# A change to a kernel

A Trainium2 kernel in raw Bass. Each change is traced through the code before it is run; then its result is given, and at the end why.

## The inputs

From the reference program:

~~~python
D_MODEL = 1024
BATCH = 1
SEQ = 512
DEPTH = 1
GRID_W = 64
MIX_WIDTH = D_MODEL
NA_HEADS = 8
NA_WIDTH = MIX_WIDTH // 2
NA_HEAD_DIM = NA_WIDTH // NA_HEADS
NA_WIN_ROWS = 8
NA_WIN_COLS = 16
HG_HEADS = 4
HG_WIDTH = MIX_WIDTH // 4
HG_VAL_DIM = HG_WIDTH // HG_HEADS
HG_KEY_DIM = 64
HG_KWIDTH = HG_HEADS * HG_KEY_DIM
HG_CHUNK = 64
MEM_TOKENS = 256
MEM_HEADS = 4
MEM_WIDTH = MIX_WIDTH // 4
MEM_HEAD_DIM = MEM_WIDTH // MEM_HEADS
IN_SPLITS = (NA_WIDTH, NA_WIDTH, NA_WIDTH,
             HG_KWIDTH, HG_KWIDTH, HG_KWIDTH,
             HG_WIDTH, HG_WIDTH,
             MEM_WIDTH)
IN_WIDTH = sum(IN_SPLITS)
PEER_HEADS = 8
PEER_NKEYS = 128
PEER_TOPK = 16
PEER_QDIM = 256
N_EXPERTS = PEER_NKEYS * PEER_NKEYS
PEER_BLOCK = 128
RMS_EPS = 1e-6
kernel_name = 'hybrid_natten_hgrn2_memxattn_peer_encoder'
_drawn_inputs = setup_inputs
def setup_inputs(seed: int = 0) -> dict:
    key = jax.random.key(seed)
    ks = jax.random.split(key, 16)
    nrm = lambda k, shape, scale: jax.random.normal(k, shape, jnp.float32) * scale
    return {
        'x': nrm(ks[0], (BATCH, SEQ, D_MODEL), 1.0),
        'mem': nrm(ks[1], (BATCH, MEM_TOKENS, D_MODEL), 1.0),
        'attn_norm_g': 1.0 + nrm(ks[2], (DEPTH, D_MODEL), 0.02),
        'w_in': nrm(ks[3], (DEPTH, D_MODEL, IN_WIDTH), D_MODEL ** -0.5),
        'na_rpb': nrm(ks[4], (DEPTH, NA_HEADS, 2 * NA_WIN_ROWS - 1, 2 * NA_WIN_COLS - 1), 0.1),
        'hg_lower_bound': nrm(ks[5], (2, DEPTH + 1, HG_KWIDTH), 0.1),
        'hg_out_norm_g': 1.0 + nrm(ks[6], (DEPTH, HG_WIDTH), 0.02),
        'mem_norm_g': 1.0 + nrm(ks[7], (DEPTH, D_MODEL), 0.02),
        'w_mem_kv': nrm(ks[8], (DEPTH, D_MODEL, 2 * MEM_WIDTH), D_MODEL ** -0.5),
        'w_out': nrm(ks[9], (DEPTH, MIX_WIDTH, D_MODEL), MIX_WIDTH ** -0.5),
        'ffn_norm_g': 1.0 + nrm(ks[10], (DEPTH, D_MODEL), 0.02),
        'peer_w_query': nrm(ks[11], (DEPTH, D_MODEL, PEER_HEADS * PEER_QDIM), D_MODEL ** -0.5),
        'peer_sub_keys': nrm(ks[12], (DEPTH, PEER_HEADS, 2, PEER_NKEYS, PEER_QDIM // 2), (PEER_QDIM // 2) ** -0.5),
        'peer_u': nrm(ks[13], (DEPTH, N_EXPERTS, D_MODEL), D_MODEL ** -0.5),
        'peer_v': nrm(ks[14], (DEPTH, N_EXPERTS, D_MODEL), 0.5),
        'final_norm_g': 1.0 + nrm(ks[15], (D_MODEL,), 0.02),
    }
def setup_inputs(seed=0):
    import zlib
    import numpy as np
    out = dict(_drawn_inputs(seed))
    spreads = {}
    factors = {'hg_out_norm_g': 13.135,
     'mem_norm_g': 5.814,
     'final_norm_g': 8.187,
     'na_rpb': 6.743,
     'ffn_norm_g': 3.519}
    for name, (base, spread) in spreads.items():
        noise = np.random.default_rng([zlib.crc32(name.encode()), seed]).standard_normal(out[name].shape)
        drawn = base * np.exp(spread * noise) if base else spread * noise
        out[name] = __import__('jax').numpy.asarray(drawn.astype(out[name].dtype))
    for name, factor in factors.items():
        out[name] = (out[name] * factor).astype(out[name].dtype)
    return out
~~~

## The kernel

This version passes the check below. Parts that the changes do not touch are left out, as marked.

~~~python
from contextlib import ExitStack
import numpy as np
import concourse.bass as bass
from concourse import mybir
F32 = mybir.dt.float32
F32R = mybir.dt.float32r
U32 = mybir.dt.uint32
ALU = mybir.AluOpType
ACT = mybir.ActivationFunctionType
AX = mybir.AxisListType
P = 128
T, D, MEM = 512, 1024, 256
NT, KD, MT = T // P, D // P, MEM // P
EPS = 1e-6
GRID_W = 64
ROWS = T // GRID_W
NA_HEADS, MEM_HEADS, HG_HEADS, HD = 8, 4, 4, 64
WIN = 16
MAXK = 3 * P
RING_SLOTS = 4
FILL_FIRST = 3
SCALE = float(HD) ** -0.5
CT_NAQ, CT_NAK, CT_NAV, CT_HGQ, CT_FF, CT_FB, CT_I, CT_G, CT_MQ = 0, 4, 8, 12, 14, 16, 18, 20, 22
LEVELS = 7
HPS = 2
PH, NKEYS, TOPK = 8, 128, 16
NEG = -3.0e38
# ... lines 28 to 37 stand in the diff
class Tally:
    def __init__(self, sem):
        self.sem, self.n = sem, 0
    def inc(self, ins):
        ins.then_inc(self.sem, 1)
        self.n += 1
        return self.n
def key_tiles(g):
# ... lines 46 to 83 left out
        kind, a, b, _ = job
# ... lines 85 to 107 left out
def build_mix(nc, dram, keep, psum):
# ... lines 109 to 113 left out
    HALVES = 3
# ... lines 115 to 117 left out
    with ExitStack() as ctx:
        def sb(name, shape, dt=F32):
            return ctx.enter_context(nc.sbuf_tensor(name, shape, dt))
        def sem(name):
            return ctx.enter_context(nc.semaphore(name))
# ... lines 123 to 131 left out
        w_hi = sb("w_hi1", [P, HALVES, KD // 2, P], F32R)
        w_lo = sb("w_lo1", [P, HALVES, KD // 2, P], F32R)
# ... lines 134 to 143 left out
        ss = sb("ss", [P, NT + MT])
# ... lines 145 to 172 left out
        s_sq, s_std, s_rstd, s_xn = sem("sumsq"), sem("std"), sem("rstd"), sem("xn_ready")
# ... lines 174 to 179 left out
        s_diag, s_osq, s_sil, s_fin = sem("diag"), sem("osq"), sem("sil"), sem("hg_fin")
        ev = {"act": act_ev, "dve": dve_ev}
        s_hhi, s_whi, s_wlo, s_half = sem("h_hi_r"), sem("w_hi_r"), sem("w_lo_r"), sem("half_used")
# ... lines 183 to 657 left out
def build_attention(nc, dram, keep, psum):
    PAIRS_NA, PAIRS = NA_HEADS // 2, (NA_HEADS + MEM_HEADS) // 2
    UNITS = PAIRS * 2 * NT
    NA_UNITS = PAIRS_NA * 2 * NT
    S_SLOTS, T_SLOTS, T_LAG, V_LAG = 5, 4, 4, 6
    with ExitStack() as ctx:
        def sb(name, shape, dt=F32):
            return ctx.enter_context(nc.sbuf_tensor(name, shape, dt))
        def sem(name):
            return ctx.enter_context(nc.semaphore(name))
        ident, x_sb, hg_out = keep["ident"], keep["x"], keep["hg_out"]
        h2hi, h2lo = keep["h2hi"], keep["h2lo"]
# ... lines 670 to 680 left out
        w_out = sb("w_out", [P, KD, D])
        h2 = keep["ring"][:, 0:NT * D].rearrange("p (n d) -> p n d", n=NT)
        ss = sb("ss2", [P, NT])
# ... lines 684 to 688 left out
        s_in, s_wo, s_u0 = sem("gain_in"), sem("wout_in"), sem("u_first_in")
        s_score, s_scaled, s_max, s_exp, s_inv, s_prob = (sem("score"), sem("scaled"), sem("nmax_ready"),
                                                          sem("exp_done"), sem("inv_ready"), sem("prob_ready"))
        s_turned, s_probT, s_pv, s_out, s_bm = (sem("turned"), sem("probT_ready"), sem("pv"), sem("mix_ready"),
                                                sem("bm_ready"))
        s_proj, s_x2, s_sq, s_std, s_rstd, s_h2 = (sem("proj"), sem("x2"), sem("sumsq2"), sem("std2_r"),
# ... lines 695 to 700 left out
        def width(u):
            return P * len(unit(u)[3])
        def rows(side):
            return slice(side * HD, side * HD + HD)
        @block.sync
        def _(sp):
            sp.dma_start(wmask[:], dram["window_masks"]).then_inc(s_mask, 16)
            sp.dma_start(x_sb[:], dram["x"].rearrange("(n p) d -> p n d", p=P)).then_inc(s_x, 16)
# ... lines 709 to 715 stand in the diff
                              ALU.add).then_inc(s_bm, 1)
        @block.gpsimd
        def _(pool):
            pool.wait_ge(s_bm, 1)
            masked_bias(pool, 1)
            for h in range(2, NA_HEADS):
                pool.wait_ge(s_scaled, NT * (h - 1))
                masked_bias(pool, h)
        def turned_h2(i, k):
            return psum[:, 4 + 2 * (i % 2) + k // 4, (k % 4) * P:(k % 4 + 1) * P]
        def h2_parts(eng, i):
            for k in range(KD):
                if k % 4 == 0 and eng is nc.scalar:
                    eng.wait_ge(s_hT, 2 * i + k // 4 + 1)
                src, c = turned_h2(i, k), slice(i * P, (i + 1) * P)
                if eng is nc.scalar:
                    eng.activation(h2hi[:, k, c], src, ACT.Identity, scale=gain[:, k:k + 1]).then_inc(s_hi, 1)
                else:
                    eng.wait_ge(s_hi, i * KD + (k // 4 + 1) * 4)
                    eng.scalar_tensor_tensor(h2lo[:, k, c], src, gain[:, k:k + 1], h2hi[:, k, c].bitcast(F32),
                                             ALU.mult, ALU.subtract).then_inc(s_lo, 1)
        @block.scalar
        def _(act):
            def exps(u):
                w = width(u)
                act.wait_ge(s_max, u + 1)
                act.activation(prob[:, u % S_SLOTS, 0:w], prob[:, u % S_SLOTS, 0:w], ACT.Exp, bias=nmax[:, u:u + 1],
                               accum_out=total[:, u:u + 1]).then_inc(s_exp, 1)
# ... lines 744 to 771 left out
        def _(dve):
# ... lines 773 to 775 left out
            def scaled_max(u):
# ... lines 777 to 781 left out
                dst = prob[:, u % S_SLOTS, 0:w]
# ... lines 783 to 832 left out
        def _(pe):
# ... lines 834 to 843 left out
            def turn(u):
# ... lines 845 to 850 left out
            def values(u):
# ... lines 852 to 883 left out
            for n in range(2 * NT):
                i, half = n // 2, slice((n % 2) * BANK, (n % 2) * BANK + BANK)
# ... lines 886 to 895 left out
def build_routing(nc, dram, keep, psum):
    HC = 2 * PH
    WSLOTS, SSLOTS = 3, 4
    with ExitStack() as ctx:
        def sb(name, shape, dt=F32):
            return ctx.enter_context(nc.sbuf_tensor(name, shape, dt))
        def sem(name):
            return ctx.enter_context(nc.semaphore(name))
        ident, chosen, acts = keep["ident"], keep["chosen"], keep["acts"]
        h2hi, h2lo, iota = keep["h2hi"], keep["h2lo"], keep["iota"]
        u_raw, u_hi, u_lo, gel = keep["u_raw"], keep["u_hi"], keep["u_lo"], keep["gel"]
        w_raw = sb("wq_raw", [P, WSLOTS, KD, P])
        w_hi = sb("wq_hi", [P, 2, KD, P], F32R)
        w_lo = sb("wq_lo", [P, 2, KD, P], F32R)
# ... lines 910 to 913 left out
        top_i = sb("top_i", [P, HC, NT, TOPK], U32)
# ... lines 915 to 917 left out
        place = sb("place", [P, PH, NT, TOPK], U32)
        place_ab = sb("place_ab", [P, 2, 2, NT, TOPK], U32)
# ... lines 920 to 926 left out
        s_whi, s_wlo = sem("wq_hi_r"), sem("wq_lo_r")
        s_u = [sem(f"u3_in{i}") for i in range(USLOTS)]
        s_uhi, s_ulo, s_act, s_gel = sem("u3_hi_r"), sem("u3_lo_r"), sem("act3_pe"), sem("gel3_r")
        s_ast = [sem("acts3_out0"), sem("acts3_out1")]
        s_q, s_qsb, s_s, s_ssb = sem("query_pe"), sem("query_sb"), sem("scores_pe"), sem("scores_sb")
        s_top, s_ab, s_eq, s_pick, s_red, s_cast = (sem("top_steps"), sem("ab_ready"), sem("eq_ready"),
                                                    sem("pick_ready"), sem("picked"), sem("top_cast"))
        s_gin, s_gexp, s_g, s_turn, s_out = (sem("gate_in"), sem("gate_exp"), sem("gate_steps"), sem("chosen_pe"),
                                             sem("chosen_sb"))
        block = ctx.enter_context(nc.Block())
        @block.sync
        def _(sp):
            for n in range(EARLY_ROUTING + 4):
                if n < HC:
                    if n >= WSLOTS:
                        sp.wait_ge(s_wlo, n - WSLOTS + 1)
# ... lines 943 to 949 stand in the diff
                    sp.dma_start(acts[m], gel[:, m % 2, :]).then_inc(s_ast[m % 2], 16)
            for i in range(2):
                sp.wait_ge(s_ast[i], 16 * (EARLY_ROUTING // 2))
            for i in range(USLOTS):
                sp.wait_ge(s_u[i], 16 * (EARLY_ROUTING // USLOTS))
        @block.scalar
        def _(act):
            def split_w(n):
# ... lines 958 to 960 left out
                act.copy(w_hi[:, n % 2, :, :], w_raw[:, n % WSLOTS, :, :]).then_inc(s_whi, 1)
            def split_u(n):
                if n >= USLOTS:
                    act.wait_ge(s_u[n % USLOTS], 16 * (n // USLOTS))
                if n >= 2:
                    act.wait_ge(s_act, n - 1)
                act.copy(u_hi[:, n % 2, :, :], u_raw[:, n % USLOTS, :, :]).then_inc(s_uhi, 1)
            act.dma_start(keysT[:], dram["sub_keys"]).then_inc(s_in, 16)
            act.dma_start(iota[:], dram["iota"]).then_inc(s_in, 16)
            split_u(0)
            split_u(1)
            split_w(0)
            split_w(1)
            for n in range(EARLY_ROUTING + 1):
                if n == EARLY_ROUTING:
# ... lines 976 to 1001 left out
        def key_numbers(eng, h):
            for c in range(2):
                dst = pick[:, h % 2, c, :, :].rearrange("p n (s a) -> p n s a", a=TOPK)
# ... lines 1005 to 1008 left out
        def rest_u(eng, n):
            if n >= 2:
                eng.wait_ge(s_act, n - 1)
            eng.wait_ge(s_uhi, n + 1)
            if n == 2:
                eng.wait_ge(s_ulo, 2)
            eng.tensor_tensor(u_lo[:, n % 2, :, :], u_raw[:, n % USLOTS, :, :], u_hi[:, n % 2, :, :].bitcast(F32),
                              ALU.subtract).then_inc(s_ulo, 1)
# ... lines 1017 to 1035 left out
        def _(dve):
# ... lines 1037 to 1064 left out
            for n in range(HC):
# ... lines 1066 to 1070 left out
                if n % 2:
# ... lines 1072 to 1087 left out
                    for c in range(2):
                        dst = pick[:, h % 2, c, :, :].rearrange("p n (s a) -> p n s a", a=TOPK)
# ... lines 1090 to 1106 left out
        def _(pe):
            for n in range(EARLY_ROUTING):
# ... lines 1109 to 1116 left out
                if n < HC:
                    pe.wait_ge(s_wlo, n + 1)
                    if n >= 2:
                        pe.wait_ge(s_qsb, n - 1)
                    for k in range(KD):
                        for a, b in ((w_hi, h2hi), (w_hi, h2lo), (w_lo, h2hi)):
                            last = pe.matmul(psum[:, n % 2, :], a[:, n % 2, k, :], b[:, k, :],
                                             start=(k == 0 and a is w_hi and b is h2hi), stop=(k == KD - 1 and a is w_lo))
                    last.then_inc(s_q, 1)
                if 1 <= n <= HC:
# ... lines 1127 to 1131 left out
                    for t in range(NT):
                        last = pe.matmul(psum[:, 2 + m % 2, t * P:(t + 1) * P], query[:, m % 2, t * P:(t + 1) * P],
# ... lines 1134 to 1136 left out
            for j in range(3):
                if j == 2:
                    pe.wait_ge(s_g, 3)
                for t in range(NT):
                    last = pe.transpose(psum[:, CHOSEN_BANKS[j], t * P:(t + 1) * P],
                                        found[:, j, t, :, :].rearrange("p h s -> p (h s)"), ident[:])
                last.then_inc(s_turn, 1)
def build_gates(nc, dram, keep, psum):
# ... lines 1145 to 1153 stand in the diff
        def sem(name):
# ... lines 1155 to 1160 stand in the diff
        s_hot_i, s_gated, s_hot_j = sem("hot_i_r"), sem("gated_r"), sem("hot_j_r")
        s_prod, s_moved = sem("gate_prod"), sem("gate_moved")
        s_st = keep["gates_out"]
# ... lines 1164 to 1169 stand in the diff
                eng.wait_ge(s, value)
        def over_chunks(eng, body):
            body(0)
            with eng.Fori(1, ITERS) as it:
# ... lines 1174 to 1206 stand in the diff
                                      ALU.is_equal).then_inc(ready, 1)
            def rest_u(turn, e):
                m = turn * USLOTS + e
                dve.wait_ge(s_act, m - 1)
# ... lines 1211 to 1226 stand in the diff
                for b in range(BATCHES):
# ... lines 1228 to 1234 stand in the diff
            def activations(turn, e):
                m = turn * USLOTS + e
                wait(pe, s_ulo, m - 1)
                wait(pe, s_gel, m - 1)
                for k in range(KD):
                    for a, b in ((u_hi, h2hi), (u_hi, h2lo), (u_lo, h2hi)):
                        last = pe.matmul(psum[:, 6 + e % 2, :], a[:, e % 2, k, :], b[:, k, :],
                                         start=(k == 0 and a is u_hi and b is h2hi), stop=(k == KD - 1 and a is u_lo))
                last.then_inc(s_act, 1)
            def body(it):
                for b in range(BATCHES):
                    batch = it * BATCHES + b
                    if b % 2 == 0:
                        activations(it, b // 2)
                    pe.wait_ge(s_gated, batch + 1)
                    pe.wait_ge(s_hot_j, batch + 1)
                    for q in range(QUADS):
                        wait(pe, s_moved, (batch - 1) * QUADS + q + 1)
                        for s in range(4):
                            last = pe.matmul(psum[:, q, s * P:(s + 1) * P], hot_j[:, b % 2, q * 4 + s, :],
# ... lines 1255 to 1260 stand in the diff
                m = turn * USLOTS + e
# ... lines 1262 to 1267 stand in the diff
                wait(act, s_ast[e % 2], (turn * (USLOTS // 2) + e // 2) * 16)
                act.activation(gel[:, e % 2, :], psum[:, 6 + e % 2, :], ACT.Gelu).then_inc(s_gel, 1)
            def body(it):
# ... lines 1271 to 1282 stand in the diff
                        act.wait_ge(s_prod, batch * QUADS + q + 1)
                        start = (b % HALF) * BATCH + q * 4
                        act.copy(chunk[:, half, :, start:start + 4],
                                 psum[:, q, :].rearrange("p (s i) -> p i s", s=4)).then_inc(s_moved, 1)
                    if b % HALF == HALF - 1:
                        act.wait_ge(s_moved, (batch + 1) * QUADS)
# ... lines 1289 to 1422 stand in the diff
                act.activation(std[:, i:i + 1], ss[:, i:i + 1], ACT.Sqrt, bias=eps[:, 0:1], scale=1.0 / D).then_inc(s_std, 1)
# ... lines 1424 to 1512 stand in the diff
    for lv in range(LEVELS):
        h = 64 >> lv
        out[:, lv] = (s // (2 * h) == t // (2 * h)) & (s // h != t // h)
    out[:, LEVELS] = s == t
    return out
def _window_masks():
    out = np.full((P, NT, 3, P), MASKED, np.float32)
    q = np.arange(P)
# ... lines 1521 to 1533 left out
def _columns(g):
    return g.reshape(-1, P).T
def build(nc, dram):
    gates = nc.dram_tensor("gates", [T // CHUNK, NKEYS, NKEYS, CHUNK], F32).ap()
    acts = nc.dram_tensor("acts", [EARLY, NKEYS, T], F32).ap()
    with ExitStack() as ctx:
        def sb(where, name, shape, dt=F32, side=None):
            return where.enter_context(nc.sbuf_tensor(name, shape, dt, side=side))
        psum = ctx.enter_context(nc.psum_tensor("psum", [P, BANKS, BANK], F32))
        keep = {"gates": gates, "acts": acts, "ident": sb(ctx, "ident", [P, P])}
        keep["gates_out"] = [ctx.enter_context(nc.semaphore(f"gates_out{i}")) for i in range(2)]
# ... lines 1545 to 1555 left out
            keep["h2hi"] = sb(ctx, "h2hi", [P, KD, T], F32R, side="right")
            keep["h2lo"] = sb(ctx, "h2lo", [P, KD, T], F32R, side="right")
            keep["u_raw"] = sb(ctx, "u_raw", [P, USLOTS, KD, P], side="right")
            build_attention(nc, dram, keep, psum)
        keep["iota"] = sb(ctx, "iota", [P, P])
        keep["u_hi"] = sb(ctx, "u_hi", [P, 2, KD, P], F32R)
        keep["u_lo"] = sb(ctx, "u_lo", [P, 2, KD, P], F32R)
        keep["gel"] = sb(ctx, "gel", [P, 2, T])
        with ExitStack() as routed:
            keep["chosen"] = sb(routed, "chosen", [P, 3, T])
# ... lines 1566 to 1568 left out
def kernel(x, mem, attn_norm_g, w_in, na_rpb, hg_lower_bound, hg_out_norm_g, mem_norm_g, w_mem_kv, w_out,
# ... lines 1570 to 1592 left out
    dram = {k[3:]: nc.dram_tensor(k, v.shape, F32, kind="ExternalInput").ap() for k, v in arrays.items()}
    dram["out"] = nc.dram_tensor("out", (T, D), F32, kind="ExternalOutput").ap()
# ... lines 1595 to 1597 left out
~~~

## The check

Each version is built for the chip and then run in the instruction-level simulator with its race detector on. The run must end, and the outputs must be finite and agree with the reference within bounds. A version can fail by a data race, a semaphore race, a deadlock, NaN or inf, wrong values, a read of memory that it has not written, or a refusal by the build. The simulator fills memory that was never written with NaN and refuses most reads of bytes that still belong to an earlier tile.

## Change 1, to the kernel above

~~~diff
--- before.py
+++ after.py
@@ -28,10 +28,11 @@
 MASKED = -1.0e30
 BANKS = 8
 BANK = 512
-EARLY_ROUTING, EARLY_GATES = 24, 16
-EARLY = EARLY_ROUTING + EARLY_GATES
-GROUP = 4
+EARLY_ROUTING = 32
+EARLY = NKEYS
 USLOTS = 4
+GATHERED = P
+DENSE = T - GATHERED
 CHUNK = 64
 CHOSEN_BANKS = (4, 5, 0)
 PICK_LAG = 6
@@ -709,7 +710,7 @@
             sp.dma_start(gain[:], dram["ffn_norm_g"]).then_inc(s_in, 16)
             sp.dma_start(w_out[:], dram["w_out"].rearrange("(k p) n -> p k n", p=P)).then_inc(s_wo, 16)
             for n in range(USLOTS):
-                sp.dma_start(keep["u_raw"][:, n, :, :], dram["peer_u"][2 * GROUP + n]).then_inc(s_u0, 16)
+                sp.dma_start(keep["u_raw"][:, n, :, :], dram["peer_u"][n]).then_inc(s_u0, 16)
             sp.wait_ge(s_u0, 16 * USLOTS)
         def masked_bias(eng, h):
             eng.tensor_tensor(bm[:, h % 2, :, :], wmask[:], bias[:, h, :].unsqueeze(1).to_broadcast([P, NT, MAXK]),
@@ -943,7 +944,7 @@
                     sp.dma_start(w_raw[:, n % WSLOTS, :, :], dram["w_query"][n]).then_inc(s_w[n % WSLOTS], 16)
                 if USLOTS <= n < EARLY_ROUTING + USLOTS:
                     sp.wait_ge(s_ulo, n - USLOTS + 1)
-                    sp.dma_start(u_raw[:, n % USLOTS, :, :], dram["peer_u"][2 * GROUP + n]).then_inc(s_u[n % USLOTS], 16)
+                    sp.dma_start(u_raw[:, n % USLOTS, :, :], dram["peer_u"][n]).then_inc(s_u[n % USLOTS], 16)
                 if n >= 4:
                     m = n - 4
                     sp.wait_ge(s_gel, m + 1)
@@ -1145,9 +1146,10 @@
     BATCH, BATCHES = 16, 2 * CHUNK // 16
     QUADS = BATCH // 4
     HALF = BATCHES // 2
-    ITERS = T // (2 * CHUNK)
+    ITERS = DENSE // (2 * CHUNK)
     PER = BATCHES // 2
-    assert EARLY_GATES == PER * ITERS and PER == USLOTS
+    TURNS = (NKEYS - EARLY_ROUTING) // USLOTS
+    assert PER == USLOTS and TURNS > ITERS + 1
     with ExitStack() as ctx:
         def sb(name, shape, dt=F32):
             return ctx.enter_context(nc.sbuf_tensor(name, shape, dt))
@@ -1155,6 +1157,7 @@
             return ctx.enter_context(nc.semaphore(name))
         chosen, gates, acts, h2hi, h2lo = keep["chosen"], keep["gates"], keep["acts"], keep["h2hi"], keep["h2lo"]
         iota, u_raw, u_hi, u_lo, gel = keep["iota"], keep["u_raw"], keep["u_hi"], keep["u_lo"], keep["gel"]
+        keep["picked"] = nc.dram_tensor("picked", [P, 3, GATHERED], F32).ap()
         hot_j = sb("hot_j", [P, 2, BATCH, P])
         hot_i = sb("hot_i", [P, 2, BATCH, P])
         chunk = sb("chunk", [P, 2, P, CHUNK])
@@ -1164,6 +1167,7 @@
         s_u = [sem(f"u4_in{i}") for i in range(USLOTS)]
         s_uhi, s_ulo, s_act, s_gel = sem("u4_hi_r"), sem("u4_lo_r"), sem("act4_pe"), sem("gel4_r")
         s_ast = [sem("acts4_out0"), sem("acts4_out1")]
+        s_picked = sem("picked_out")
         block = ctx.enter_context(nc.Block())
         def wait(eng, s, value):
             if not (isinstance(value, int) and value <= 0):
@@ -1174,33 +1178,34 @@
                 body(it)
         @block.sync
         def _(sp):
-            def load(turn, e, source):
+            def load(turn, e):
                 m = turn * USLOTS + e
                 sp.wait_ge(s_act, m - USLOTS + 1)
-                sp.dma_start(u_raw[:, e, :, :],
-                             dram["peer_u"][bass.ds(source, 1), :, :, :].rearrange("a p k j -> p (a k) j")).then_inc(s_u[e], 16)
+                sp.dma_start(u_raw[:, e, :, :], dram["peer_u"][bass.ds(EARLY_ROUTING + m, 1), :, :, :]
+                             .rearrange("a p k j -> p (a k) j")).then_inc(s_u[e], 16)
             def store(turn, e):
                 m = turn * USLOTS + e
                 sp.wait_ge(s_gel, m + 1)
                 sp.dma_start(acts[bass.ds(EARLY_ROUTING + m, 1), :, :].rearrange("a j t -> j (a t)"),
                              gel[:, e % 2, :]).then_inc(s_ast[e % 2], 16)
-            with sp.Fori(0, ITERS - 1) as it:
+            sp.dma_start(keep["picked"], chosen[:, :, 0:GATHERED]).then_inc(s_picked, 16)
+            with sp.Fori(0, TURNS - 1) as it:
                 for e in range(PER):
-                    load(it + 1, e, 2 * GROUP + EARLY_ROUTING + (it + 1) * USLOTS + e)
+                    load(it + 1, e)
                     store(it, e)
             for e in range(PER):
-                load(ITERS, e, e)
-                store(ITERS - 1, e)
+                store(TURNS - 1, e)
+            sp.wait_ge(s_picked, 16)
             for i in range(2):
-                sp.wait_ge(s_ast[i], 16 * (EARLY_GATES // 2))
+                sp.wait_ge(s_ast[i], 16 * (TURNS * USLOTS // 2))
             for i in range(USLOTS):
-                sp.wait_ge(s_u[i], 16 * ITERS)
+                sp.wait_ge(s_u[i], 16 * (TURNS - 1))
         @block.vector
         def _(dve):
             def one_hots(eng_it, b):
                 batch = eng_it * BATCHES + b
                 wait(dve, s_prod, (batch - 1) * QUADS)
-                tokens = bass.ds(batch * BATCH, BATCH)
+                tokens = bass.ds(batch * BATCH + GATHERED, BATCH)
                 for hot, row, ready in ((hot_i, 0, s_hot_i), (hot_j, 1, s_hot_j)):
                     dve.tensor_tensor(hot[:, b % 2, :, :], iota[:].unsqueeze(1).to_broadcast([P, BATCH, P]),
                                       chosen[:, row, tokens].unsqueeze(2).to_broadcast([P, BATCH, P]),
@@ -1211,16 +1216,22 @@
                 dve.wait_ge(s_uhi, m - 1)
                 dve.tensor_tensor(u_lo[:, e % 2, :, :], u_raw[:, e % USLOTS, :, :], u_hi[:, e % 2, :, :].bitcast(F32),
                                   ALU.subtract).then_inc(s_ulo, 1)
+            def rest_ahead(it, e):
+                if e + 2 < PER:
+                    rest_u(it, e + 2)
+                else:
+                    rest_u(it + 1, e + 2 - PER)
             def body(it):
                 for b in range(BATCHES):
                     one_hots(it, b)
                     if b % 2:
-                        e = b // 2 + 2
-                        if e < PER:
-                            rest_u(it, e)
-                        else:
-                            rest_u(it + 1, e - PER)
+                        rest_ahead(it, b // 2)
             over_chunks(dve, body)
+            with dve.Fori(ITERS, TURNS - 1) as it:
+                for e in range(PER):
+                    rest_ahead(it, e)
+            for e in range(2, PER):
+                rest_u(TURNS - 1, e)
         @block.gpsimd
         def _(pool):
             with pool.Fori(0, ITERS) as it:
@@ -1228,7 +1239,7 @@
                     batch = it * BATCHES + b
                     pool.wait_ge(s_hot_i, batch + 1)
                     pool.tensor_tensor(hot_i[:, b % 2, :, :], hot_i[:, b % 2, :, :],
-                                       chosen[:, 2, bass.ds(batch * BATCH, BATCH)].unsqueeze(2).to_broadcast([P, BATCH, P]),
+                                       chosen[:, 2, bass.ds(batch * BATCH + GATHERED, BATCH)].unsqueeze(2).to_broadcast([P, BATCH, P]),
                                        ALU.mult).then_inc(s_gated, 1)
         @block.tensor
         def _(pe):
@@ -1255,6 +1266,9 @@
                                              hot_i[:, b % 2, q * 4 + s, :], start=True, stop=True)
                         last.then_inc(s_prod, 1)
             over_chunks(pe, body)
+            with pe.Fori(ITERS, TURNS) as it:
+                for e in range(PER):
+                    activations(it, e)
         @block.scalar
         def _(act):
             def split_u(turn, e):
@@ -1262,6 +1276,11 @@
                 wait(act, s_u[e], 16 * turn)
                 act.wait_ge(s_act, m - 1)
                 act.copy(u_hi[:, e % 2, :, :], u_raw[:, e, :, :]).then_inc(s_uhi, 1)
+            def split_ahead(it, e):
+                if e + 2 < PER:
+                    split_u(it, e + 2)
+                else:
+                    split_u(it + 1, e + 2 - PER)
             def gelu(turn, e):
                 m = turn * USLOTS + e
                 act.wait_ge(s_act, m + 1)
@@ -1271,12 +1290,8 @@
                 for b in range(BATCHES):
                     batch, half = it * BATCHES + b, b // HALF
                     if b % 2 == 0:
-                        e = b // 2
-                        gelu(it, e)
-                        if e + 2 < PER:
-                            split_u(it, e + 2)
-                        else:
-                            split_u(it + 1, e + 2 - PER)
+                        gelu(it, b // 2)
+                        split_ahead(it, b // 2)
                     if b % HALF == 0:
                         wait(act, s_st[half], it * 16)
                     for q in range(QUADS):
@@ -1289,134 +1304,126 @@
                         act.dma_start(gates[bass.ds(it * 2 + half, 1), :, :, :].rearrange("c j i t -> j (c i) t"),
                                       chunk[:, half, :, :]).then_inc(s_st[half], 16)
             over_chunks(act, body)
+            with act.Fori(ITERS, TURNS - 1) as it:
+                for e in range(PER):
+                    gelu(it, e)
+                    split_ahead(it, e)
+            for e in range(PER):
+                gelu(TURNS - 1, e)
+                if e + 2 < PER:
+                    split_u(TURNS - 1, e + 2)
 def build_experts(nc, dram, keep, psum):
-    TILES, E = NKEYS, GROUP
-    GROUPS = TILES // E
-    PAIRS, EARLY_PAIRS = GROUPS // 2, EARLY // (2 * E)
-    UR, VR, GR, SR = USLOTS, 2, 4, 4
+    E = USLOTS
+    ROUNDS = NKEYS // E
+    MT_DENSE, SPOTS = 2 * (DENSE // P), 2 * (DENSE // P)
+    QUADS, COLS = GATHERED // 4, 32
+    OPEN = ROUNDS // 2
+    PER = QUADS // (ROUNDS - OPEN)
+    VG = 8
+    assert PER == 2 and SPOTS + 2 <= BANKS
     with ExitStack() as ctx:
         def sb(name, shape, dt=F32):
             return ctx.enter_context(nc.sbuf_tensor(name, shape, dt))
         def sem(name):
             return ctx.enter_context(nc.semaphore(name))
-        x_sb, h2hi, h2lo, gates, acts = keep["x"], keep["h2hi"], keep["h2lo"], keep["gates"], keep["acts"]
+        x_sb, gates, acts, iota = keep["x"], keep["gates"], keep["acts"], keep["iota"]
         s_gates = keep["gates_out"]
-        u_raw, u_hi, u_lo, gel = keep["u_raw"], keep["u_hi"], keep["u_lo"], keep["gel"]
+        v_raw = keep["u_raw"][:].rearrange("p s k j -> p s (k j)")
+        v_hi = keep["h2hi"][:].rearrange("p (s k) t -> p s (k t)", s=E)
+        v_lo = keep["h2lo"][:].rearrange("p (s k) t -> p s (k t)", s=E)
         eps = sb("eps4", [P, 1])
-        v_raw = sb("v_raw", [P, VR, D])
-        g_sb = sb("g_sb", [P, GR, T])
-        v_hi = sb("v_hi", [P, 2 * E, D], F32R)
-        v_lo = sb("v_lo", [P, 2 * E, D], F32R)
-        wgt = sb("wgt", [P, 2, T])
-        w_hi = sb("w_hi", [P, 2 * E, T], F32R)
-        w_lo = sb("w_lo", [P, 2 * E, T], F32R)
-        fgain = v_raw[:, 0, :]
+        act_in = sb("act_in", [P, E, DENSE])
+        g_in = sb("g_in", [P, E, DENSE])
+        wgt = sb("wgt", [P, 2, DENSE])
+        w_hi = sb("w_hi", [P, E, DENSE], F32R)
+        w_lo = sb("w_lo", [P, E, DENSE], F32R)
+        picked = sb("picked_sb", [P, 3, GATHERED])
+        flat = sb("flat", [P, 2, GATHERED])
+        row_i = sb("row_i", [P, GATHERED], U32)
+        spot_i = sb("spot_i", [P, GATHERED], U32)
+        spot = sb("spot", [P, GATHERED])
+        coef = sb("coef", [P, 4, QUADS * COLS])
+        window = sb("window", [P, 2, 4, COLS])
+        rows = sb("rows", [P, VG, D])
+        fgain = sb("fgain", [P, D])
+        junk = sb("junk", [P, D])
         ss = sb("ss4", [P, NT])
         std = sb("std4", [P, NT])
         rstd = sb("rstd4", [P, NT])
-        s_u = [sem(f"u_in{i}") for i in range(UR)]
-        s_v = [sem(f"v_in{i}") for i in range(VR)]
-        s_g = [sem(f"g_in{i}") for i in range(GR)]
-        s_uhi, s_ulo, s_vhi, s_vlo = sem("u_hi_r"), sem("u_lo_r"), sem("v_hi_r"), sem("v_lo_r")
-        s_act, s_gel, s_wgt, s_whi, s_wlo = sem("act_pe"), sem("gel_r"), sem("wgt_r"), sem("w_hi_r"), sem("w_lo_r")
-        s_outp, s_acc = sem("out_pe"), sem("acc_r")
-        s_fg, s_sq, s_std, s_rstd, s_fin, s_store = (sem("fgain_in"), sem("sumsq4"), sem("std4_r"), sem("rstd4_r"),
-                                                     sem("final_r"), sem("stored"))
+        s_v = [sem(f"v_in{i}") for i in range(E)]
+        s_a = [sem(f"act_in{i}") for i in range(E)]
+        s_g = [sem(f"g_in{i}") for i in range(E)]
+        s_rows = [sem(f"rows_in{i}") for i in range(VG)]
+        s_vhi, s_vlo, s_wgt, s_whi, s_wlo = sem("v_hi_r"), sem("v_lo_r"), sem("wgt_r"), sem("w_hi_r"), sem("w_lo_r")
+        s_out, s_quad = sem("out_pe"), sem("quad_pe")
+        s_picked, s_flat, s_index, s_spot, s_coef, s_window = (sem("picked_in"), sem("flat_r"), sem("index_r"),
+                                                               sem("spot_in"), sem("coef_r"), sem("window_r"))
+        s_acc, s_fg, s_sq, s_std, s_rstd, s_fin, s_store = (sem("acc_r"), sem("fgain_in"), sem("sumsq4"), sem("std4_r"),
+                                                            sem("rstd4_r"), sem("final_r"), sem("stored"))
         block = ctx.enter_context(nc.Block())
         def wait(eng, s, value):
             if not (isinstance(value, int) and value <= 0):
                 eng.wait_ge(s, value)
-        def over_pairs(eng, body):
+        def over_rounds(eng, body):
             body(0, "first")
-            with eng.Fori(1, 1 + EARLY_PAIRS) as it:
-                body(it * 2, "early")
-            body((1 + EARLY_PAIRS) * 2, "again")
-            with eng.Fori(2 + EARLY_PAIRS, PAIRS - 1) as it:
-                body(it * 2, "own")
-            body((PAIRS - 1) * 2, "last")
-        def own(g, e, kind):
-            return g * E + e - (0 if kind == "first" else EARLY)
+            with eng.Fori(1, OPEN) as it:
+                body(it, "plain")
+            body(OPEN, "open")
+            with eng.Fori(OPEN + 1, ROUNDS - 1) as it:
+                body(it, "both")
+            body(ROUNDS - 1, "last")
+        def quads_of(it, kind):
+            return [] if kind in ("first", "plain") else [((it - OPEN) * PER + z, z) for z in range(PER)]
         @block.sync
         def _(sp):
-            def load_u(g, e, kind):
-                n = g * E + e
-                tile = bass.ds(n, 1)
-                wait(sp, s_wgt, n - UR + 1)
-                if kind == "early":
-                    sp.dma_start(u_raw[:, e % UR, 0:T // P, :],
-                                 acts[bass.ds(n - 2 * E, 1), :, :].rearrange("a j (b c) -> j (a b) c", c=P)).then_inc(s_u[e % UR], 16)
-                else:
-                    sp.dma_start(u_raw[:, e % UR, :, :],
-                                 dram["peer_u"][tile, :, :, :].rearrange("a p k j -> p (a k) j")).then_inc(s_u[e % UR], 16)
-            def load_g(g, e):
-                n = g * E + e
-                wait(sp, s_wgt, n - GR + 1)
-                sp.dma_start(g_sb[:, e % GR, :].rearrange("p (c t) -> p c t", t=CHUNK),
-                             gates[:, :, bass.ds(n, 1), :].rearrange("c j a t -> j c (a t)")).then_inc(s_g[e % GR], 16)
-            def loads(g, kind):
-                if kind == "first":
-                    for s in s_gates:
-                        sp.wait_ge(s, 16 * (T // (2 * CHUNK)))
-                for e in range(2 * E):
-                    if not (kind == "first" and e < UR):
-                        load_u(g, e, kind)
-                    load_g(g, e)
-            over_pairs(sp, loads)
-            sp.wait_ge(s_vlo, TILES)
-            sp.dma_start(fgain, dram["final_norm_g"].to_broadcast([P, D])).then_inc(s_fg, 16)
+            sp.dma_start(picked[:], keep["picked"]).then_inc(s_picked, 16)
+            for s in s_gates:
+                sp.wait_ge(s, 16 * (DENSE // (2 * CHUNK)))
+            def loads(it, kind):
+                for e in range(E):
+                    n = it * E + e
+                    wait(sp, s_wgt, n - E + 1)
+                    sp.dma_start(act_in[:, e, :], acts[bass.ds(n, 1), :, GATHERED:T].rearrange("a j t -> j (a t)")).then_inc(s_a[e], 16)
+                    sp.dma_start(g_in[:, e, :].rearrange("p (c t) -> p c t", t=CHUNK),
+                                 gates[0:DENSE // CHUNK, :, bass.ds(n, 1), :].rearrange("c j a t -> j c (a t)")).then_inc(s_g[e], 16)
+                    wait(sp, s_vlo, n - E + 1)
+                    sp.dma_start(v_raw[:, e, :], dram["peer_v"][bass.ds(n, 1), :, :].rearrange("a j d -> j (a d)")).then_inc(s_v[e], 16)
+            over_rounds(sp, loads)
+            sp.dma_start(fgain[:], dram["final_norm_g"].to_broadcast([P, D])).then_inc(s_fg, 16)
             for i in range(NT):
                 sp.wait_ge(s_fin, 2 * i + 2)
                 sp.dma_start(dram["out"][i * P:(i + 1) * P, :], x_sb[:, i, :]).then_inc(s_store, 16)
             sp.wait_ge(s_store, 16 * NT)
         @block.gpsimd
         def _(pool):
-            for n in range(VR):
-                pool.dma_start(v_raw[:, n, :], dram["peer_v"][n]).then_inc(s_v[n], 16)
-            with pool.Fori(1, TILES // VR) as it:
-                for e in range(VR):
-                    n = it * VR + e
-                    pool.wait_ge(s_vlo, n - VR + 1)
-                    pool.dma_start(v_raw[:, e, :], dram["peer_v"][bass.ds(n, 1), :, :].rearrange("a j d -> j (a d)")).then_inc(s_v[e], 16)
-        def arrived(eng, sems, g, e, slots):
-            eng.wait_ge(sems[e % slots], (g * (E // slots) + e // slots + 1) * 16)
-        def look_ahead(split, g, e, kind):
-            if e < 2 * E - 2:
-                split(g, e + 2, kind)
-            elif kind in ("again", "own"):
-                split(g + 2, e + 2 - 2 * E, kind)
+            pool.memset(coef[:], 0.0).then_inc(s_coef, 1)
+            values = dram["peer_v"].rearrange("i j d -> (i j) d")
+            spots = acts.rearrange("i j (t a) -> (i j t) a", a=1)
+            pool.wait_ge(s_index, 2)
+            for t in range(GATHERED):
+                pool.indirect_dma_start(spot[:, t:t + 1], None, spots,
+                                        bass.IndirectOffsetOnAxis(ap=spot_i[:, t:t + 1], axis=0)).then_inc(s_spot, 16)
+            for q in range(QUADS):
+                for j in range(4):
+                    t, slot = j * QUADS + q, (q % 2) * 4 + j
+                    if q >= 2:
+                        pool.wait_ge(s_quad, q - 1)
+                    pool.indirect_dma_start(rows[:, slot, :], None, values,
+                                            bass.IndirectOffsetOnAxis(ap=row_i[:, t:t + 1], axis=0)).then_inc(s_rows[slot], 16)
         @block.scalar
         def _(act):
-            def split_u(g, e, kind):
-                wait(act, s_u[e % UR], (g * (E // UR) + e // UR) * 16)
-                wait(act, s_act, own(g, e, kind) - 1)
-                act.copy(u_hi[:, e % 2, :, :], u_raw[:, e % UR, :, :]).then_inc(s_uhi, 1)
-            def activate(g, e, kind):
-                act.wait_ge(s_act, own(g, e, kind) + 1)
-                look_ahead(split_u, g, e, kind)
-                wait(act, s_wgt, g * E + e - 1)
-                act.activation(gel[:, e % 2, :], psum[:, e % SR, :], ACT.Gelu).then_inc(s_gel, 1)
-            def body(g, kind):
-                if kind == "again":
-                    split_u(g, 0, kind)
-                    split_u(g, 1, kind)
-                if kind == "first":
-                    activate(g, 0, kind)
-                    activate(g, 1, kind)
-                for half in range(2):
-                    for e in range(half * E, half * E + E):
-                        n = g * E + e
-                        if kind != "early" and not (kind == "first" and e < 2):
-                            activate(g, e, kind)
-                        act.wait_ge(s_wgt, n + 1)
-                        wait(act, s_outp, (g + half - 1) * 8)
-                        act.copy(w_hi[:, e, :], wgt[:, e % 2, :]).then_inc(s_whi, 1)
-                    for e in range(half * E, half * E + E):
-                        arrived(act, s_v, g, e, VR)
-                        act.copy(v_hi[:, e, :], v_raw[:, e % VR, :]).then_inc(s_vhi, 1)
-            over_pairs(act, body)
+            def body(it, kind):
+                for e in range(E):
+                    n = it * E + e
+                    act.wait_ge(s_v[e], (it + 1) * 16)
+                    wait(act, s_out, n - E + 1)
+                    act.copy(v_hi[:, e, :], v_raw[:, e, :]).then_inc(s_vhi, 1)
+                    act.wait_ge(s_wgt, n + 1)
+                    act.copy(w_hi[:, e, :], wgt[:, e % 2, :]).then_inc(s_whi, 1)
+            over_rounds(act, body)
             for i in range(NT):
-                act.wait_ge(s_acc, GROUPS * 8 - (8 - 2 * (i + 1)))
-                act.activation(gel[:].rearrange("p a t -> p (a t)"), x_sb[:, i, :], ACT.Square, accum_out=ss[:, i:i + 1]).then_inc(s_sq, 1)
+                act.wait_ge(s_acc, 2 * i + 2)
+                act.activation(junk[:], x_sb[:, i, :], ACT.Square, accum_out=ss[:, i:i + 1]).then_inc(s_sq, 1)
                 act.wait_ge(s_sq, i + 1)
                 if i == 0:
                     act.wait_ge(s_rstd, 1)
@@ -1424,89 +1431,83 @@
         @block.vector
         def _(dve):
             dve.memset(eps[:], EPS).then_inc(s_rstd, 1)
-            def rest_u(g, e, kind):
-                dve.wait_ge(s_uhi, own(g, e, kind) - 1)
-                dve.tensor_tensor(u_lo[:, e % 2, :, :], u_raw[:, e % UR, :, :], u_hi[:, e % 2, :, :].bitcast(F32),
-                                  ALU.subtract).then_inc(s_ulo, 1)
-            def rest_v(g, e):
-                dve.wait_ge(s_vhi, g * E + e + 1)
-                dve.tensor_tensor(v_lo[:, e, :], v_raw[:, e % VR, :], v_hi[:, e, :].bitcast(F32), ALU.subtract).then_inc(s_vlo, 1)
-            def accumulate(g, m):
-                dve.wait_ge(s_outp, g * 8 + m + 1)
-                dst = x_sb[:, m // 2, (m % 2) * BANK:(m % 2 + 1) * BANK]
-                dve.tensor_tensor(dst, psum[:, SR + m % 4, :], dst, ALU.add).then_inc(s_acc, 1)
-            def body(g, kind):
-                if kind == "again":
-                    rest_u(g, 0, kind)
-                    rest_u(g, 1, kind)
-                if kind == "first":
-                    look_ahead(rest_u, g, 0, kind)
-                    look_ahead(rest_u, g, 1, kind)
-                for half in range(2):
-                    for e in range(half * E, half * E + E):
-                        n = g * E + e
-                        if kind == "early":
-                            dve.wait_ge(s_u[e % UR], (g * (E // UR) + e // UR) * 16)
-                            activated = u_raw[:, e % UR, 0:T // P, :].rearrange("p a b -> p (a b)")
-                        else:
-                            if not (kind == "first" and e < 2):
-                                look_ahead(rest_u, g, e, kind)
-                            dve.wait_ge(s_gel, own(g, e, kind) + 1)
-                            activated = gel[:, e % 2, :]
-                        arrived(dve, s_g, g, e, GR)
-                        wait(dve, s_wlo, n - 1)
-                        dve.tensor_tensor(wgt[:, e % 2, :], activated, g_sb[:, e % GR, :], ALU.mult).then_inc(s_wgt, 1)
-                        dve.wait_ge(s_whi, n + 1)
-                        dve.tensor_tensor(w_lo[:, e, :], wgt[:, e % 2, :], w_hi[:, e, :].bitcast(F32), ALU.subtract).then_inc(s_wlo, 1)
-                    for m in range(8):
-                        if not (kind == "first" and half == 0):
-                            accumulate(g + half - 1, m)
-                        if m % 2 == 0:
-                            rest_v(g, half * E + m // 2)
-            over_pairs(dve, body)
-            for m in range(8):
-                accumulate(GROUPS - 1, m)
+            dve.wait_ge(s_picked, 16)
+            dve.scalar_tensor_tensor(flat[:, 0, :], picked[:, 0, :], float(NKEYS), picked[:, 1, :], ALU.mult, ALU.add).then_inc(s_flat, 1)
+            dve.wait_ge(s_flat, 1)
+            dve.tensor_copy(row_i[:], flat[:, 0, :]).then_inc(s_index, 1)
+            dve.scalar_tensor_tensor(flat[:, 1, :], flat[:, 0, :], float(T), iota[:], ALU.mult, ALU.add).then_inc(s_flat, 1)
+            dve.wait_ge(s_flat, 2)
+            dve.tensor_copy(spot_i[:], flat[:, 1, :]).then_inc(s_index, 1)
+            def body(it, kind):
+                if kind == "open":
+                    dve.wait_ge(s_spot, 16 * GATHERED)
+                    dve.wait_ge(s_coef, 1)
+                    dve.tensor_tensor(coef[:, :, COLS - 1::COLS], spot[:].rearrange("p (j q) -> p j q", j=4),
+                                      picked[:, 2, :].rearrange("p (j q) -> p j q", j=4), ALU.mult).then_inc(s_coef, 1)
+                    dve.wait_ge(s_coef, 2)
+                for e in range(E):
+                    n = it * E + e
+                    for q, z in quads_of(it, kind):
+                        if e == 2 * z:
+                            wait(dve, s_quad, q - 1)
+                            dve.tensor_copy(window[:, z, :, :], coef[:, :, bass.ds(q * (COLS - 1) + COLS - 1, COLS)]).then_inc(s_window, 1)
+                    dve.wait_ge(s_a[e], (it + 1) * 16)
+                    dve.wait_ge(s_g[e], (it + 1) * 16)
+                    wait(dve, s_wlo, n - 1)
+                    dve.tensor_tensor(wgt[:, e % 2, :], act_in[:, e, :], g_in[:, e, :], ALU.mult).then_inc(s_wgt, 1)
+                    dve.wait_ge(s_vhi, n + 1)
+                    dve.tensor_tensor(v_lo[:, e, :], v_raw[:, e, :], v_hi[:, e, :].bitcast(F32), ALU.subtract).then_inc(s_vlo, 1)
+                    dve.wait_ge(s_whi, n + 1)
+                    dve.tensor_tensor(w_lo[:, e, :], wgt[:, e % 2, :], w_hi[:, e, :].bitcast(F32), ALU.subtract).then_inc(s_wlo, 1)
+            over_rounds(dve, body)
+            def accumulate(i, half, bank):
+                dst = x_sb[:, i, half * BANK:(half + 1) * BANK]
+                dve.tensor_tensor(dst, psum[:, bank, :], dst, ALU.add).then_inc(s_acc, 1)
+            dve.wait_ge(s_quad, QUADS)
+            for half in range(2):
+                accumulate(0, half, SPOTS + half)
+            dve.wait_ge(s_out, NKEYS)
+            for m in range(SPOTS):
+                accumulate(1 + m // 2, m % 2, m)
             dve.wait_ge(s_fg, 16)
             for i in range(NT):
                 dve.wait_ge(s_std, i + 1)
                 dve.reciprocal(rstd[:, i:i + 1], std[:, i:i + 1]).then_inc(s_rstd, 1)
                 dve.wait_ge(s_rstd, i + 2)
-                dve.wait_ge(s_acc, GROUPS * 8)
+                dve.wait_ge(s_acc, 2 * NT)
                 for half in range(2):
                     c = slice(half * BANK, (half + 1) * BANK)
                     dve.scalar_tensor_tensor(x_sb[:, i, c], x_sb[:, i, c], rstd[:, i:i + 1], fgain[:, c],
                                              ALU.mult, ALU.mult).then_inc(s_fin, 1)
         @block.tensor
         def _(pe):
-            def activations(g, e, kind):
-                wait(pe, s_ulo, own(g, e, kind) - 1)
-                wait(pe, s_gel, own(g, e, kind) - SR + 1)
-                for k in range(KD):
-                    for a, b in ((u_hi, h2hi), (u_hi, h2lo), (u_lo, h2hi)):
-                        last = pe.matmul(psum[:, e % SR, :], a[:, e % 2, k, :], b[:, k, :],
-                                         start=(k == 0 and a is u_hi and b is h2hi), stop=(k == KD - 1 and a is u_lo))
-                last.then_inc(s_act, 1)
-            def outputs(g, half):
-                pe.wait_ge(s_wlo, (g + 1) * E)
-                pe.wait_ge(s_vlo, (g + 1) * E)
-                for m in range(8):
+            def outputs(n, e, kind):
+                pe.wait_ge(s_wlo, n + 1)
+                pe.wait_ge(s_vlo, n + 1)
+                for m in range(SPOTS):
                     t, c = slice((m // 2) * P, (m // 2 + 1) * P), slice((m % 2) * BANK, (m % 2 + 1) * BANK)
-                    wait(pe, s_acc, g * 8 + m - 3)
-                    for e in range(half * E, half * E + E):
-                        for a, b in ((w_hi, v_hi), (w_hi, v_lo), (w_lo, v_hi)):
-                            last = pe.matmul(psum[:, SR + m % 4, :], a[:, e, t], b[:, e, c],
-                                             start=(e == half * E and a is w_hi and b is v_hi),
-                                             stop=(e == half * E + E - 1 and a is w_lo))
-                    last.then_inc(s_outp, 1)
-            def body(g, kind):
+                    for a, b in ((w_hi, v_hi), (w_hi, v_lo), (w_lo, v_hi)):
+                        last = pe.matmul(psum[:, m, :], a[:, e, t], b[:, e, c],
+                                         start=(kind == "first" and e == 0 and a is w_hi and b is v_hi),
+                                         stop=(kind == "last" and e == E - 1 and a is w_lo))
+                last.then_inc(s_out, 1)
+            def quad(it, q, z, kind):
+                pe.wait_ge(s_window, q + 1)
+                for j in range(4):
+                    pe.wait_ge(s_rows[z * 4 + j], (it - OPEN + 1) * 16)
                 for half in range(2):
-                    if kind != "early":
-                        for e in range(E):
-                            activations(g, half * E + e, kind)
-                    if not (kind == "first" and half == 0):
-                        outputs(g + half - 1, 1 - half)
-            over_pairs(pe, body)
-            outputs(GROUPS - 1, 1)
+                    c = slice(half * BANK, (half + 1) * BANK)
+                    for j in range(4):
+                        last = pe.matmul(psum[j * COLS:(j + 1) * COLS, SPOTS + half, :], window[:, z, j, :], rows[:, z * 4 + j, c],
+                                         start=(kind == "open" and z == 0), stop=(kind == "last" and z == PER - 1))
+                last.then_inc(s_quad, 1)
+            def body(it, kind):
+                for e in range(E):
+                    outputs(it * E + e, e, kind)
+                    for q, z in quads_of(it, kind):
+                        if e == 2 * z + 1:
+                            quad(it, q, z, kind)
+            over_rounds(pe, body)
 def _level_masks():
     s, t = np.arange(P)[:, None], np.arange(P)[None, :]
     out = np.zeros((P, LEVELS + 1, P), np.float32)
~~~

### Trace

1. Hunks in order.
 - Constants: EARLY_ROUTING 24→32, EARLY = NKEYS = 128, GATHERED 128, DENSE 384, GROUP removed.
 - Attention and routing loads: `peer_u` index loses `2 * GROUP`.
 - Gates: ITERS 4→3, TURNS 24, new DRAM `picked`, semaphore `s_picked`, token offset GATHERED, and tail loops on sync, vector, tensor and scalar.
 - Experts: rewritten. V tiles live in `u_raw`, `h2hi`, `h2lo`; new buffers from `act_in` to `junk`; banks 0-5 dense and 6-7 for the gathered 128 tokens; indirect gathers on gpsimd; new semaphores.

2. Early tiles. Attention loads tiles 0..3, routing loads `peer_u[n]` for n=4..35, and gates uses tile `EARLY_ROUTING + m`, m=0..95. Turn 0 uses the preloaded 32..35. `load(it + 1, e)` covers m=4..95. The index is consistent. Whether the left-out routing lines spread 32 tiles correctly is not visible.

3. Gates tails. Vector: the chunk loop with it=0..2 ends at rest (3,0),(3,1); `Fori(ITERS, TURNS - 1)` does (3,2),(3,3),(4,0),(4,1) up to (23,0),(23,1); then (23,2),(23,3). Scalar follows the same pattern: gelu for turns 3..22, then turn 23 with two splits. Tensor: activations for turns 3..23. Counts at m=50: tensor waits ulo ≥49 and gel ≥49, and both exist before act 51. Reload at m waits `s_act` ≥ m-3, so tile m-4 has been consumed. Final waits: `s_u` 16*23 and `s_ast` 16*48, matching 23 loads and 48 stores. No cycle here.

4. Dense gates. Tokens are `batch * BATCH + GATHERED`: batch 0 gives 128, batch 23 gives 496..511. Chunk index it*2+half is 0..5. Experts read `gates[0:6]` and `acts[..., 128:512]`; output tile m//2 is added to `x_sb[:, 1 + m // 2]`. The tokens agree, and every `gates` chunk read has been written.

5. Gather arithmetic. flat0 = i*128+j ≤ 16383; flat1 = flat0*512+t ≤ 8388607, below 2^24, so fp32 is exact. `spots` flattens (i j t) with the same weights. The `s_flat` waits separate dependent vector operations, as the Trainium skill's DRAIN warning in "VectorE: DVE Perf Modes" requires.

6. Window. Coefficients sit at columns 31+32q; the window starts at 31q+31. q=0: 31..62 catches 31 at column 0. q=16: 527..558 catches 543 at column 16. q=31: 992..1023 catches 1023 at column 31. The neighbours fall at offsets q-32 and q+32, outside. Token t=j*32+q lands on PSUM partition j*32+q, which is right.

7. PSUM accumulation. Banks 0..5 start only at n=0. Banks 6,7 start at q=0 once for each j, and each j owns one quadrant. The first_mm zero region is bank × written quadrants, per the Trainium skill's "PSUM — Partial Sum Buffer", so no j clears another. Vector reads banks 6,7 after `s_quad` 32 and banks 0..5 after `s_out` 128.

8. Expert pipeline. n=0: no slot waits apply. n=4: act waits `s_out` ≥1 before overwriting `v_hi[0]`; v_lo and w_lo follow through `s_vhi` and `s_whi`. n=127: act waits `s_out` ≥124. `wgt` reuse waits `s_wlo` ≥ n-1. V reload waits `s_vlo` ≥ n-3, and `act_in`/`g_in` wait `s_wgt` ≥ n-3. Rows: q=2 waits `s_quad` ≥1; tensor at it=17, z=0 waits 32 on its slot, the second gather. Window slot z waits quad q-2. All are satisfiable, and each slot semaphore has a single DMA in flight.

9. `s_coef`: pool raises it to 1, vector waits 1, raises it to 2, waits 2. Only one source can meet each. `s_spot` waits for the full 2048. No semaphore race.

10. Is the SBUF that experts allocates free at block entry? The final gates copies are issued by scalar: `act.dma_start(gates[...], chunk[:, half, :, :]).then_inc(s_st[half], 16)`. Within gates the largest wait is `wait(act, s_st[half], it * 16)` with it=2, i.e. 32. The count reaches 48, and only `sp.wait_ge(s, 16 * (DENSE // (2 * CHUNK)))` in the next builder waits for 48. So both third copies out of `chunk` may still be reading when the gates block ends, as far as any semaphore says.

11. Layout, counted from the start of `chosen` (6144 B). `hot_j` and `hot_i` take 16384 each, so `chunk` spans 38912..104448, half 1 from 71680. If experts starts at the base freed by `chosen`, ignoring the small `eps`: act_in to 6144, g_in 12288, wgt 15360, w_hi 21504, w_lo 27648, picked 29184, flat 30208, row_i, spot_i and spot to 31744, coef 31744..48128, window to 49152, rows 49152..81920. If `chosen` stays allocated, coef is 37888..54272. Under this stacked placement coef crosses into `chunk` half 0 either way. The exit line of `routed` is left out but does not decide this.

12. Who writes those bytes, and after what? `pool.memset(coef[:], 0.0).then_inc(s_coef, 1)` is pool's first instruction, with no wait. It overwrites bytes 38912..48128 of `chunk[:, 0]`, the source of the third half-0 copy. The `s_gates` wait is on sync, and nothing passes it to pool before the memset.

13. The gathers into `rows`: pool waits `s_index` 2, which comes from vector after `s_picked` 16. Sync issues the `picked` load before its `s_gates` waits, so this chain carries no order from them either. `rows` covers parts of both halves of `chunk`; q=0 and q=1 gathers have no further wait.

14. Would old code have had this? There, unguarded pool DMAs filled only `v_raw`, the first 8 KiB. `v_hi` reached past 38912, but its writes came after `s_wgt`, hence after the gate loads and `s_gates`. The old layout was ordered; the new early pool writes bypass that chain.

15. Could a block end cover it? Scalar finishing its stream means the DMA was issued; the Trainium skill's "DMA: Bandwidth & Descriptors" gives the full completion semaphore as the ordering available. The other DMAs in these blocks are waited on explicitly. The roughly 21 tail turns after the last copy make it finish early in real time, but elapsed time is no ordering. Values would therefore probably be right while the accesses remain unordered.

16. Remaining: space. The new experts buffers are about 88 KiB beside roughly 21 KiB of kept left tensors and 64 KiB on the right, well below the limit. fp32 memset, U32 index copies and [P,1] offsets raise no stated legality rule.

17. Weighing: arithmetic, slots and counts close. The fault met first is the unwaited memset of `coef` over `chunk` while the last gate store has no observed completion, followed by the row gathers. The forecast is a data race report. The doubt is whether the block boundary counts as waiting for that DMA.

Verdict before the run: it fails with a data race (chance of passing: 27 in 100).

### Result

The version failed with a data race.

~~~text
RaceCondition: Single-core race (core 0)
WRITE(coef) without proper synchronization with prior op READ(chunk) that updates gates_out0 to 48, but this WRITE only waited on gates_out0 >= 32. The prior op is SDMA packets on HWDGE queue of Activation (qActDynamicHW) engines 0,1,2,3,4,5,6,7,8,9,10,11,12,13,14,15 (#13 on engine 0).
Prior Instruction I-8268 : ACT DMACopy out=[dt.float32@gates_set:R[Activation_tmp_8266][[8192, 128], [1, 8192]], R64[Activation_bcreg1_lo:Activation_bcreg1_hi]] in=[dt.float32@chunk_set:[[16384, 128], [1, 8192]], R64[Activation_bcreg1_lo:Activation_bcreg1_hi]] queue=qActDynamicHW mode=Copy oob_is_err=True cce_op=AluOpType.bypass single_packet=False ant_dge_precooked=True  update:S[gates_out0]+=16
Current Instruction I-8743 :  PL Memset out=[dt.float32@coef_set:[[4096, 128], [1, 4096]]] mode=Const constant=0  update:S[coef_r]++1
~~~

## Trying a fix

Step 12 found this fault: I-8743 is pool's memset of `coef`, I-8268 scalar's third copy out of `chunk`, raising `gates_out0` to 48, with only 32 waited. Both counts must reach pool before its first write, which also covers step 13's gathers into `rows`.

~~~diff
--- before.py
+++ after.py
@@ -1397,4 +1397,6 @@
         @block.gpsimd
         def _(pool):
+            for s in s_gates:
+                pool.wait_ge(s, 16 * (DENSE // (2 * CHUNK)))
             pool.memset(coef[:], 0.0).then_inc(s_coef, 1)
             values = dram["peer_v"].rearrange("i j d -> (i j) d")
~~~

Three copies per half raise each `gates_out` semaphore to 48, so the new waits can be met and depend on nothing in the experts block. They order the memset and every gather after all reads of `chunk`. No space or count changes. Buffers written earlier by sync and vector end below `chunk` in the layout of step 11. The remaining risk is a hidden fault in the indirect gathers or the windowed matmuls, which have not run yet; a pass is likely. Chance of passing: 77 in 100.

The patched version passed the check.

The run confirms that pool's two waits order the memset and the row gathers, though no chip ran the patched version. The patch cures the fault. "Both counts must reach pool before its first write" is too strong: in step 11's layout, which guesses at left-out placement, `coef` meets half 0 alone, and `gates_out1` is needed only for `rows`. The gathers into `spot`, below `chunk` there, lose their freedom to overlap the last copies.

## Why change 1 failed

A DMA's source bytes are free for a writer on another engine or queue once its full completion count has been awaited on a chain that reaches that writer; the Trainium skill's "DMA: Bandwidth & Descriptors" gives that count as the ordering available. In the older kernel pool filled only `v_raw`, below `chunk` in step 11's placement, and `v_hi` followed the gate loads through `s_wgt`.

On a chip nothing orders the pair in the failing version either, so the hazard is genuine. However, 21 turns of activations follow the last copy, so corruption is unlikely; not run.

The trace in hindsight. The forecast was right. Steps 10 to 12 decided it, and they hold: counts 48 against 32, the overlap of `coef` with `chunk` half 0, and the unguarded memset.

The layout in step 11 rested on a guess about stacked placement and the unseen exit of `routed`; the message confirms an overlap but not the addresses. The result settles the doubt in step 17: the block's end did not count as waiting for the DMA. The second hazard, the `rows` gathers of step 13, is not named by the message; in the patched version the same waits on pool precede them. Its pass also agrees with steps 2 to 9 and 16 under the simulator.

To carry over. When a rewritten block starts writing early into reused SBUF, find, for each semaphore, the last DMA that reads or writes the old buffer and check that its full count is awaited before the block ends or on a chain reaching the new writer; a wait placed in the new block on another queue, with nothing linking it to the writer, does not serve.
